# A change to a kernel

A Trainium2 kernel in raw Bass for eight cores. Each change is traced through the code before it is run; then its result is given, and at the end why.

## The inputs

From the reference program:

~~~python
D_MODEL = 1024
BATCH = 8
SEQ = 2048
DEPTH = 2
CHUNK = 128
A_GROUPS = 4
A_GROUP_DIM = 128
A_WIDTH = A_GROUPS * A_GROUP_DIM
B_HEADS = 4
B_HEAD_DIM = 64
B_VDIM = 2 * B_HEAD_DIM
B_WIDTH = B_HEADS * B_VDIM
Q_BLOCK = 128
C_WINDOWS = (2, 4, 8, 16)
C_GROUPS = len(C_WINDOWS)
C_GROUP_DIM = 128
C_WIDTH = C_GROUPS * C_GROUP_DIM
N_BRANCH = 3
BRANCH_WIDTH = 512
IN_A = 2 * A_WIDTH
IN_Q = B_HEADS * 2 * B_HEAD_DIM
IN_K = B_HEADS * 2 * B_HEAD_DIM
IN_V = B_WIDTH
IN_C = C_WIDTH
IN_G = N_BRANCH * D_MODEL
IN_TOTAL = IN_A + IN_Q + IN_K + IN_V + IN_C + IN_G
SPLITS = tuple(int(s) for s in np.cumsum([IN_A, IN_Q, IN_K, IN_V, IN_C]))
D_FF = -(-8 * D_MODEL // (3 * 256)) * 256
EPS = 1e-6
kernel_name = "hybrid_gated_gmlp_diffattn_pool_block"
def setup_inputs(seed: int = 0) -> dict:
    key = jax.random.key(seed)
    ks = jax.random.split(key, 24)
    f32 = jnp.float32
    nrm = lambda k, shape, scale: jax.random.normal(k, shape, f32) * scale
    gain = lambda k, shape: 1.0 + 0.05 * jax.random.normal(k, shape, f32)
    L = DEPTH
    return {
        "x": jax.random.normal(ks[0], (BATCH, SEQ, D_MODEL), f32),
        "norm_mix_pre": gain(ks[1], (L, D_MODEL)),
        "w_in": nrm(ks[2], (L, D_MODEL, IN_TOTAL), D_MODEL ** -0.5),
        "gmlp_norm_g": gain(ks[3], (L, A_WIDTH)),
        "gmlp_norm_b": nrm(ks[4], (L, A_WIDTH), 0.02),
        "gmlp_w_s": nrm(ks[5], (L, A_GROUPS, CHUNK, CHUNK), CHUNK ** -0.5),
        "gmlp_b_s": gain(ks[6], (L, A_GROUPS, CHUNK)),
        "lambda_q1": nrm(ks[7], (L, B_HEAD_DIM), 0.1),
        "lambda_k1": nrm(ks[8], (L, B_HEAD_DIM), 0.1),
        "lambda_q2": nrm(ks[9], (L, B_HEAD_DIM), 0.1),
        "lambda_k2": nrm(ks[10], (L, B_HEAD_DIM), 0.1),
        "diff_subln_g": gain(ks[11], (L, B_VDIM)),
        "pool_w": nrm(ks[12], (L, C_GROUPS, C_GROUP_DIM, C_GROUP_DIM), C_GROUP_DIM ** -0.5),
        "pool_scale": gain(ks[13], (L, C_WIDTH)),
        "w_branch": nrm(ks[14], (L, N_BRANCH, BRANCH_WIDTH, D_MODEL), BRANCH_WIDTH ** -0.5),
        "w_out": nrm(ks[15], (L, D_MODEL, D_MODEL), D_MODEL ** -0.5),
        "norm_mix_post": gain(ks[16], (L, D_MODEL)),
        "norm_ffn_pre": gain(ks[17], (L, D_MODEL)),
        "w_ffn_in": nrm(ks[18], (L, D_MODEL, 2 * D_FF), D_MODEL ** -0.5),
        "w_ffn_out": nrm(ks[19], (L, D_FF, D_MODEL), D_FF ** -0.5),
        "norm_ffn_post": gain(ks[20], (L, D_MODEL)),
    }
~~~

## The kernel

This version passes the check below. Parts that the changes do not touch are left out, as marked.

~~~python
import math
from contextlib import ExitStack
import numpy as np
import concourse.bass as bass
import concourse.mybir as mybir
from concourse.bass_utils import run_bass_kernel_spmd
F32 = mybir.dt.float32
BF16 = mybir.dt.bfloat16
AF = mybir.ActivationFunctionType
ALU = mybir.AluOpType
AX = mybir.AxisListType
D = 1024
S_LEN = 2048
DFF = 2816
EPS = 1e-6
# ... lines 16 to 21 stand in the diff
RING = (5, 6, 7)
# ... lines 23 to 28 left out
        self.at = {}
# ... lines 30 to 34 left out
        self.before = {}
        self.bank = {}
        self.last_in_bank = {}
        self.ring = list(RING)
    def inc(self, sem, key, by=1):
        self.n[sem] = self.n.get(sem, 0) + by
        self.at[sem, key] = self.n[sem]
        return self.sems[sem], by
    def ev(self, sem, key):
        if self.strict and (sem, key) not in self.at:
            raise KeyError((sem, key))
        return self.sems[sem], self.at.get((sem, key), 0)
    def take(self, key, bank=None, hold=False):
# ... lines 48 to 51 left out
        self.before[key] = self.last_in_bank.get(bank)
        self.last_in_bank[bank] = key
        self.bank[key] = bank
# ... lines 55 to 69 left out
    def wait_ge(self, sem, value):
        return self
    def then_inc(self, sem, value=1):
        return self
# ... lines 74 to 97 left out
    def dma_start(self, *a, **k):
        return self
# ... lines 100 to 103 left out
    def wait_ge(self, sem, value):
        if sem is None or value <= self.passed.get(sem.name, 0):
            return
        self.passed[sem.name] = value
        self.e.wait_ge(sem, value)
def key_chunks(H, qb):
    n = (H * 8 + qb + 1) * 128
    return [(a, min(1024, n - a)) for a in range(0, n, 1024)]
class Order:
    MM = 0.216
    LAG = 0.2
    GBPS = 0.28
    def __init__(self, first=None):
        self.first = first
        self.now = 0.0
        self.progress = 0.0
        self.paused = True
        self.pe = []
        self.n = 0
        self.order = {"act": [], "dve": [], "pool": [], "sp": []}
# ... lines 124 to 127 left out
        self.after = {}
        self.done = {}
# ... lines 130 to 139 left out
        self.gating = 0
        self.xr = 0
        self.label = {}
        self.att = None
# ... lines 144 to 147 left out
    def op(self, engine, label, dur, urgent, needs, mb=None, table=None):
        self.n += 1
        self.backlog[engine] += dur
        item = [engine, label, dur, urgent, self.n, mb, table, 0.0]
        missing = [x for x in needs if x not in self.done]
        for x in needs:
            if x in self.done:
                item[7] = max(item[7], self.done[x] + self.LAG)
        if missing:
            self.held[label] = [item, len(missing)]
            for x in missing:
                self.after.setdefault(x, []).append(label)
        else:
            self.able[engine].append(item)
        return label
    def happened(self, label, time):
        self.done[label] = time
# ... lines 165 to 183 left out
        engine, label, dur, urgent, n, mb, table, ready = item
# ... lines 185 to 204 left out
        while label not in self.done:
# ... lines 206 to 211 left out
        if block not in self.place:
# ... lines 213 to 218 left out
    def item(self, label, dur, needs=(), frees=None, hold=False, held=False):
# ... lines 220 to 237 left out
    def event(self, label, dur, needs, frees, then=None):
# ... lines 239 to 244 left out
    def there(self, needs, frees):
        if any(x not in self.done or self.done[x] + self.LAG > self.now for x in needs):
            return False
        if frees:
            was = self.release.get(self.ring[0])
            return was is None or (was in self.done and self.done[was] + self.LAG <= self.now)
        return True
# ... lines 252 to 261 left out
    def dense(self, label, dur, block, needs=(), frees=None, hold=False, held=False):
        self.use(block, label)
        if self.first:
            needs = list(needs) + [("load", self.place[block])]
        steps = 0
        self.run_events()
        while not self.there(needs, frees if not held else None):
            self.now += 0.1
            self.stall += 0.1
            steps += 1
            if steps > 3000:
                raise RuntimeError(("no end", label, needs, self.events[:3], list(self.held)[:5]))
            self.run_events()
        self.item(label, dur, needs, frees, hold, held)
        if not self.paused:
            self.progress += dur
# ... lines 278 to 280 left out
    def copy_out(self, key, engine=None):
# ... lines 282 to 286 left out
        label = ("SS", kind, s, t, which)
# ... lines 288 to 292 left out
    def tail(self, kind, s, t, then_h):
        def summed():
            last = kind == "f" and STAGES[s - 1][0] == 1
            for oc in range(8):
                n = None
                if kind == "f":
                    n = self.xr
                    self.xr += 1
                    x = self.op("sp", ("xr", s, t, oc, n), 0.1, 1, [self.label["xn", n - NXR]] if n >= NXR else [], mb=0.25)
                    self.label["xn", n] = ("xn", kind, s, t, oc, n)
                else:
                    x = ("xo", s, 0 if t == 0 else 1 if oc < 6 else oc - 4)
# ... lines 305 to 312 stand in the diff
                self.sums(kind, s, t, "x", [("sqx", kind, s, t, oc) for oc in range(8)], lambda: self.h(kind, s, t))
        self.sums(kind, s, t, "p", [("sq", kind, s, t, oc) for oc in range(8)], summed)
    def h(self, kind, s, t):
        for oc in range(8):
            self.op("dve", ("h", kind, s, t, oc), 0.78, 1, [("rs", kind, s, t, "x")])
    def attention(self, s, total):
        H = STAGES[s][1]
        qk = []
        for qb in range(8):
            for hh in range(4):
                u = qb * 4 + hh
                ch = key_chunks(H, qb)
                for c, (a, n) in enumerate(ch):
                    qk.append((u, c, a, n, c == len(ch) - 1))
# ... lines 327 to 333 stand in the diff
    def qk_needs(self):
        a = self.att
        u, c, first, n, last = a["qk"][a["i"]]
# ... lines 337 to 343 stand in the diff
            self.tr()
# ... lines 345 to 349 left out
    def qk(self):
        a = self.att
        s = a["s"]
        H = STAGES[s][1]
        needs = self.qk_needs()
        u, c, first, n, last = a["qk"][a["i"]]
        a["i"] += 1
        qb, h = u // 4, u % 4
        key = ("Q", s, h, qb // 4)
        needs.append(("ev", key))
        for t4 in range(first // 512, (first + n + 511) // 512):
            needs.append(("ev", ("K", s - 1 if H and t4 < 2 else s, h, t4 % 2)))
        if n > 512:
            halves = (0, 1)
# ... lines 364 to 367 left out
        label = ("qk", s, u, c)
# ... lines 369 to 382 left out
    def tr(self):
        a = self.att
        need, u, r, nb, last = a["tr"].pop(0)
        label = ("tr", a["s"], u, r, a["round"])
        wt = ("wt", a["s"], u, r, a["round"])
        self.item(label, 0.07 * nb, [need], wt)
        if last:
            self.happened(("taken", a["s"], u), self.now)
# ... lines 391 to 408 stand in the diff
            yt = ("yt", s, qb)
            self.event(yt, 0.4, [y], ("ye", s, qb), lambda: self.op("act", ("ye", s, qb), 0.7, 0, [("pe", yt)]))
    def finish_attention(self):
        a = self.att
        a["targets"] = [0.0 for x in a["targets"]]
        while a["i"] < len(a["qk"]) or a["tr"] or a["pv"] or any(e[0][0] == "yt" for e in self.events):
            self.run_events()
            self.now += 0.1
        self.att = None
    def proj(self, s, what, i, t):
        feature = what in ("K", "Q", "gu")
        key = (what, s, i, t) if feature else (what, s, i)
        t2 = t if feature else i // 4
        needs = [("h", "i", s, t2, 7) if s < 2 else ("h", "f", s - 1, t2, 7)]
# ... lines 423 to 428 left out
    def qkv(self, s):
# ... lines 430 to 446 left out
        for g in range(4):
# ... lines 448 to 455 stand in the diff
                G, U = ("FG", s, j, t), ("FU", s, j, t)
                th, gm, ga = ("th", G, i), ("gm", s, j, t, i), ("ga", s, j, t, i)
                self.label["t", i] = gm
                self.label["ga", s, j, t] = ga
                before = [self.label["t", i - 2]] if i >= 2 else []
                self.dense(G, 8 * self.MM, (s, "fin", j), need, gm)
                self.op("act", th, 0.62, 0, [("pe", G)] + before, table=("exp", "gelu"))
                self.op("dve", gm, 0.7, 0, [th])
# ... lines 464 to 480 stand in the diff
                key = self.proj(s, "gu", g, t)
                self.op("act", ("gelu", key), 0.62, 0, [("pe", key)], table=("gelu",))
        gbc = self.op("sp", ("gbc", s), 0.1, 0, [self.label["t", self.gating - 1]] if s else [], mb=0.5)
        def gv(ch):
            key = self.proj(s, "gv", ch, None)
            before = [("vn", s, ch - 2)] if ch >= 2 else []
# ... lines 487 to 489 left out
            before = [("pe", ("mx", s, ch - 2))] if ch >= 2 else []
# ... lines 491 to 513 left out
    def gate_group(self, s, dc, t, branch, G, B, blocks, done, needs):
        i = self.gating
        self.gating += 1
        self.label["t", i] = done
        before = [self.label["t", i - 2]] if i >= 2 else []
        th = ("th", G, i)
        self.dense(G, 8 * self.MM, blocks[0], (), th)
        self.op("act", th, 0.62, 0, [("pe", G)] + before, table=("exp", "gelu"))
        needs = needs()
        self.dense(B, 4 * self.MM, blocks[1], needs, done)
        return th
    def gates(self, s):
        self.force("SS")
        for dc in range(8):
# ... lines 528 to 543 left out
        for label in labels:
# ... lines 545 to 547 left out
    def merge(self, s):
        xo = [("pe", ("B", s, 7, 1, 2))]
        self.xr_before[s] = self.xr
        self.op("sp", ("xo", s, 0), 0.1, 1, xo, mb=2.0)
# ... lines 552 to 579 stand in the diff
        if self.first:
            for m, block in enumerate(self.first.loads):
                needs = []
# ... lines 583 to 589 stand in the diff
        self.first_norm(0, 1)
        self.force("SS")
        for s in range(4):
            self.qkv(s)
            if s == 0:
# ... lines 595 to 601 stand in the diff
                self.ffn_out(s)
            self.paused = True
# ... lines 604 to 613 stand in the diff
        while True:
# ... lines 615 to 622 left out
    for what in ("K", "V", "Q", "pp", "gv", "gu"):
# ... lines 624 to 627 left out
    for oc in range(8):
        for p in range(2):
            names["fout", oc, p] = 1408
    for dc in range(8):
# ... lines 632 to 637 left out
BLOCKS = {name: (i, n) for i, (name, n) in enumerate(block_sizes().items())}
# ... lines 639 to 645 stand in the diff
    lamd = dt_in("lam", [2, 256])
    wsTd = dt_in("wsT", [2, 128, 512])
    bsd = dt_in("bs", [2, 512])
    wpd = dt_in("wp", [2, 128, 512])
    trid = dt_in("tri", [128, 128])
# ... lines 651 to 659 stand in the diff
    V = sb("V", [128, 16, 512], BF16)
    QY = sb("QY", [128, 4, 1024], BF16)
    HB = sb("HB", [128, 2, 8, 1024], BF16)
    R6 = sb("R6", [128, 22528], BF16)
    R7 = sb("R7", [128, 8, 1024], F32)
    WS = sb("WS", [128, NSLOT, SLOT], BF16)
    PB = sb("PB", [128, 2, 2, 2048], BF16)
    WT = sb("WT", [128, 2, 512], BF16)
    XR = sb("XR", [128, NXR, 512], F32)
    TG = sb("TG", [128, 2, 512], F32)
    TM = sb("TM", [128, 2, 512], F32)
# ... lines 671 to 673 left out
    cols = sb("cols_s", [128, 2 * NCOL], F32)
    subc = sb("subc", [128, 2], F32)
    lamc = sb("lamc", [128, 2, 8], F32)
# ... lines 677 to 689 left out
    ps = es.enter_context(nc.psum_tensor("ps", [128, 8, 512], F32))
    names = [
        "pe_mm", "pe_half", "pe_ss", "pe_qk", "pe_tr", "pe_pv", "pe_yt",
        "act_copy", "act_th", "act_sc", "act_sq", "act_rs", "act_exp", "act_wt", "act_oc", "act_y", "act_ye", "act_gelu", "act_lam",
        "dve_const", "dve_copy", "dve_max", "dve_w", "dve_gm", "dve_ga", "dve_mac", "dve_mc", "dve_xn", "dve_h", "dve_bn",
# ... lines 695 to 701 stand in the diff
    ev, inc = C.ev, C.inc
    plan = Order(Order())
    order = plan.order
# ... lines 705 to 707 left out
    ub, yA, yC, pooled, mb = r6(0, 4), r6(8192, 4), r6(12288, 4), r6(16384, 4), r6(0, 8)
    zc = R6[:, 4096:8192].rearrange("p (c e) -> p c e", c=8)
    vall = R6[:, 20480:22528].bitcast(F32).rearrange("p (c e) -> p c e", c=2)
    xo0 = R6[:, 8192:16384].bitcast(F32).rearrange("p (c t) -> p c t", c=8)
    xo1 = R6[:, 16384:22528].bitcast(F32).rearrange("p (c t) -> p c t", c=6)
    gbc = TG
    lamb = TG[:].rearrange("p a b -> p (a b)")[:, 0:512].rearrange("p (l c) -> p l c", l=2)
    def bank(b):
        return ps[:, b, :]
    def tile_of(t):
        return slice(t * 512, (t + 1) * 512)
    def X(s):
        return HB[:, s % 2]
    def Y(s):
        return HB[:, 1 - s % 2]
    def h_buffer(kind, s):
# ... lines 724 to 730 stand in the diff
        return WS[:, plan.place[block] % NSLOT, :]
    def block_source(block):
        s, name = block[0], block_name(block)
# ... lines 734 to 741 stand in the diff
            block = plan.loads[m]
            src, n = block_source(block)
            if m >= NSLOT:
# ... lines 745 to 751 stand in the diff
# ... lines 752 to 758 left out
        def f(s, qb):
# ... lines 760 to 764 left out
            e.tensor_tensor(out=ff[:], in0=r1, in1=r1, op=ALU.mult).then_inc(*inc("pool_f", (s, qb, "rr")))
            g.wait_ge(*ev("pool_f", (s, qb, "rr")))
            e.tensor_tensor(out=ff[:], in0=ff[:], in1=ssq[:, qb % 2, :], op=ALU.mult).then_inc(*inc("pool_f", (s, qb, "ms")))
            g.wait_ge(*ev("pool_f", (s, qb, "ms")))
            e.tensor_scalar(out=ff[:], in0=ff[:], scalar1=1.0 / 128, scalar2=EPS, op0=ALU.mult, op1=ALU.add).then_inc(
# ... lines 770 to 774 left out
        def rst(s, ch):
# ... lines 776 to 778 left out
            e.tensor_scalar(out=r, in0=v, scalar1=EPS, scalar2=None, op0=ALU.add).then_inc(*inc("pool_rst", (s, ch, "eps")))
# ... lines 780 to 792 left out
    def sp_program(e):
        p = Waits(e)
# ... lines 795 to 808 stand in the diff
            p.wait_ge(*ev("dve_vn", (s, 7)))
# ... lines 810 to 832 stand in the diff
            else:
                p.wait_ge(*ev("dve_lam", (1, "s2")))
            l = STAGES[s][0]
            e.dma_start(out=gbc[:].rearrange("p a b -> p (a b)"), in_=bcd[l:l + 1, :].partition_broadcast(128)).then_inc(*inc("GBC", s, 16))
        e.dma_start(out=cols[:], in_=colsd).then_inc(*inc("COLS", 0, 16))
# ... lines 838 to 844 stand in the diff
        p.wait_ge(*ev("OUT1", (4, 7)))
    def pe_program(e):
        pe = Waits(e)
        def loaded(block):
            pe.wait_ge(*ev(f"WS{plan.place[block] % NSLOT}", block))
# ... lines 850 to 855 left out
        def hm_ready(s, t):
            pe.wait_ge(*ev("dve_h", ("i", s, t, 7) if s < 2 else ("f", s - 1, t, 7)))
# ... lines 858 to 872 left out
        def ffn_in(what, s, j, t):
            block = (s, "fin", j)
            pe.wait_ge(*ev("dve_h", ("o", s - 1, t, 7)))
            loaded(block)
# ... lines 877 to 883 stand in the diff
# ... lines 884 to 892 left out
            else:
# ... lines 894 to 900 stand in the diff
            else:
# ... lines 902 to 908 stand in the diff
                src = QY
                pe.wait_ge(*ev("act_ye", (s, 4 * t + 3)))
            else:
                w = slot(block)[:, 0:1024].rearrange("p (i k c) -> p i k c", i=2, k=4)[:, i // 2]
                src = yC if i else yA
                if i == 0:
                    pe.wait_ge(*ev("dve_ya", (s, 4 * t + 3)))
                else:
                    for g in range(4):
                        key = ("pw", s, g, t)
# ... lines 919 to 925 stand in the diff
            fs = slice((oc % 2) * 128, (oc % 2 + 1) * 128)
            group(("O", s, t, oc), [(w[:, kc, fs], mb[:, kc, tile_of(t)]) for kc in range(8)])
        def sums(kind, s, t, which):
            key = ("SS", kind, s, t, which)
            C.take(key)
            pe.wait_ge(*ev("act_sq", (kind, s, t, 7, which)))
# ... lines 932 to 968 left out
        def pool_w(s, g, t):
            key = ("pw", s, g, t)
            C.take(key)
            pe.wait_ge(*ev("WPL", STAGES[s][0]))
            pe.wait_ge(*ev("act_copy", ("pm", s, 4 * t + 3)))
            pe.wait_ge(*C.free(key))
            e.matmul(bank(C.bank[key]), wpl[:, g, :], pooled[:, g, tile_of(t)], start=True, stop=True).then_inc(*inc("pe_mm", key))
        def qk(s, u, c):
            H, qb, h = STAGES[s][1], u // 4, u % 4
            chunks = key_chunks(H, qb)
            first, n = chunks[c]
            halves = plan.by[s, u, c]
            key = ("Q", s, h, qb // 4)
            pe.wait_ge(*ev(plan.evac[key], key))
            for t4 in range(first // 512, (first + n + 511) // 512):
                key = ("K", s - 1 if H and t4 < 2 else s, h, t4 % 2)
                pe.wait_ge(*ev(plan.evac[key], key))
# ... lines 986 to 1050 left out
        what, s = key[0], key[1]
# ... lines 1052 to 1064 left out
        src = bank(C.bank[key])
        return src.rearrange("p (g t) -> p g t", g=4) if key[0] == "pm" else src
    def act_program(e):
        a = Waits(e)
        def run(sem, key, out, in_, func, scale=1.0, bias=0.0):
            e.activation(out=out, in_=in_, func=func, scale=scale, bias=bias).then_inc(*inc(sem, key))
# ... lines 1071 to 1084 left out
        def sc(kind, s, t, oc):
            key = ("F", s, oc, t, 1) if kind == "f" else ("O", s, t, oc)
            a.wait_ge(*ev("pe_mm", key))
            if kind == "f":
                a.wait_ge(*ev(f"ST{t}", ("o", s - 1)))
            run("act_sc", (kind, s, t, oc), R7[:, oc, tile_of(t)], bank(C.bank[key]), AF.Copy, 0.5)
            C.frees(key, "act_sc", (kind, s, t, oc))
        def sq(kind, s, t, oc):
            a.wait_ge(*ev("act_sc", (kind, s, t, oc)))
# ... lines 1094 to 1100 stand in the diff
        def rs(kind, s, t, which):
            key = ("SS", kind, s, t, which)
            a.wait_ge(*ev("pe_ss", key))
            if kind == "f" and which == "p":
                a.wait_ge(*ev("dve_ga", (s, 21, 1)))
            if kind == "o" and which == "p":
                a.wait_ge(*ev("dve_mc", (s, 7, 1)))
            run("act_rs", (kind, s, t, which, "ln"), TM[:, t, :], bank(C.bank[key]), AF.Ln, 1.0 / D, EPS)
            C.frees(key, "act_rs", (kind, s, t, which, "ln"))
            a.wait_ge(*ev("act_rs", (kind, s, t, which, "ln")))
            run("act_rs", (kind, s, t, which), TM[:, t, :], TM[:, t, :], AF.Exp, -0.5)
        def exp(s, u, c, comp):
            first, n = key_chunks(STAGES[s][1], u // 4)[c]
            halves = plan.by[s, u, c]
            par = u % 2
# ... lines 1116 to 1120 left out
            src = ps[:, 2 * comp + halves[0]:2 * comp + halves[-1] + 1, :].rearrange("p a b -> p (a b)")[:, 0:n]
            e.activation(out=PB[:, par, comp, first:first + n], in_=src, func=AF.Exp, bias=st[:, par, nm + comp:nm + comp + 1],
                         scale=1.0, accum_out=st[:, par, 8 + 2 * c + comp:9 + 2 * c + comp]).then_inc(*inc("act_exp", (s, u, c, comp)))
# ... lines 1124 to 1158 left out
        def gelu(key):
            what, s, i = key[0:3]
# ... lines 1161 to 1166 left out
                    a.wait_ge(*ev("dve_vn", (s, i - 2)))
# ... lines 1168 to 1177 stand in the diff
    def two_before(s, u, r):
        return rounds[round_of[s, u, r] - 2]
    def dve_program(e):
# ... lines 1181 to 1183 left out
        def stt(sem, key, out, in0, scalar, in1, op0, op1):
            e.scalar_tensor_tensor(out=out, in0=in0, scalar=scalar, in1=in1, op0=op0, op1=op1).then_inc(*inc(sem, key))
# ... lines 1186 to 1190 left out
        def lambdas():
            for l in range(2):
                v = lamb[:, l, :]
                d.wait_ge(*ev(f"LAM{l}", 0))
                tt("dve_lam", (l, "p1"), v[:, 0:64], v[:, 0:64], v[:, 64:128], ALU.mult)
                tt("dve_lam", (l, "p2"), v[:, 128:192], v[:, 128:192], v[:, 192:256], ALU.mult)
                d.wait_ge(*ev("dve_lam", (l, "p2")))
                e.reduce_sum(out=lamc[:, l, 2:3], in_=v[:, 0:64], axis=AX.X).then_inc(*inc("dve_lam", (l, "s1")))
                e.reduce_sum(out=lamc[:, l, 3:4], in_=v[:, 128:192], axis=AX.X).then_inc(*inc("dve_lam", (l, "s2")))
        def neg_lambda():
            d.wait_ge(*ev("act_lam", 0))
            for l in range(2):
                tt("dve_lam", (l, "d"), lamc[:, l, 6:7], lamc[:, l, 5:6], lamc[:, l, 4:5], ALU.subtract)
                d.wait_ge(*ev("dve_lam", (l, "d")))
                e.tensor_scalar(out=lamc[:, l, 0:1], in0=lamc[:, l, 6:7], scalar1=-lambda_init_fn(l), scalar2=None,
                                op0=ALU.add).then_inc(*inc("dve_lam", l))
# ... lines 1207 to 1226 left out
        def mg(s, dc, t, branch, i):
# ... lines 1228 to 1230 left out
            if branch == 0:
                out = R7[:, dc, tile_of(t)]
                if s and STAGES[s - 1][0] == 0:
                    d.wait_ge(*ev(f"ST{t}", ("f", s)))
                elif s:
                    d.wait_ge(*ev(f"OUT{t}", (s, 7)))
            else:
                out = TM[:, i % 2, :]
                if dc or t:
                    d.wait_ge(*ev("dve_mac", (s, dc, 0) if t else (s, dc - 1, 1)))
# ... lines 1241 to 1246 left out
        def mc(s, dc, t, i):
# ... lines 1248 to 1258 stand in the diff
            par = u % 2
            d.wait_ge(*ev("pe_qk", (s, u, c)))
            src = ps[:, 2 * comp + halves[0]:2 * comp + halves[-1] + 1, :].rearrange("p a b -> p (a b)")[:, 0:n]
            col = lambda k: st[:, par, k + comp:k + comp + 1]
            e.tensor_reduce(out=col(2 if c else 0), in_=src, axis=AX.X, op=ALU.max, negate=True).then_inc(
# ... lines 1264 to 1267 left out
        def weights(s, u):
# ... lines 1269 to 1292 left out
            d.wait_ge(*ev("dve_lam", l))
# ... lines 1294 to 1306 left out
        def xn(kind, s, t, oc, n):
            x = R7[:, oc, tile_of(t)]
            gcol = layer(kind, s) * NCOL + (8 if kind == "o" else 24) + oc
            d.wait_ge(*ev("act_rs", (kind, s, t, "p")))
            stt("dve_xn", (kind, s, t, oc, "f"), x, x, cols[:, gcol:gcol + 1], TM[:, t, :], ALU.mult, ALU.mult)
            if kind == "f":
                res = XR[:, n % NXR, :]
                d.wait_ge(*ev(f"XR{n % NXR}", n))
            elif t == 0:
                res = xo0[:, oc, :]
                d.wait_ge(*ev("XO0", s))
            elif oc < 6:
                res = xo1[:, oc, :]
                d.wait_ge(*ev("XO1", s))
            else:
                res = XR[:, oc - 6, :]
                d.wait_ge(*ev(f"XO{oc - 4}", s))
            d.wait_ge(*ev("dve_xn", (kind, s, t, oc, "f")))
# ... lines 1325 to 1327 left out
        def h(kind, s, t, oc):
            l = layer(kind, s)
            gcol = (l + 1) * NCOL if kind == "f" else l * NCOL + (16 if kind == "o" else 0)
            d.wait_ge(*ev("act_rs", (kind, s, t, "x")))
            stt("dve_h", (kind, s, t, oc), h_buffer(kind, s)[:, oc, tile_of(t)], R7[:, oc, tile_of(t)],
                cols[:, gcol + oc:gcol + oc + 1], TM[:, t, :], ALU.mult, ALU.mult)
        def bn(s, ch):
            d.wait_ge(*ev("act_gelu", ("gv", s, ch)))
            e.bn_stats(out=gst[:, ch % 2, 0:6], in_=vall[:, ch % 2, :]).then_inc(*inc("dve_bn", (s, ch, "s")))
            d.wait_ge(*ev("dve_bn", (s, ch, "s")))
            e.bn_aggr(out=gst[:, ch % 2, 6:8], in_=gst[:, ch % 2, 0:6]).then_inc(*inc("dve_bn", (s, ch)))
        def vn(s, ch):
# ... lines 1340 to 1347 left out
            elif ch == 0:
                d.wait_ge(*ev("dve_ws", STAGES[s][0]))
# ... lines 1350 to 1367 left out
        d.wait_ge(*ev("COLS", 0))
# ... lines 1369 to 1384 stand in the diff
        C.restart()
# ... lines 1386 to 1391 left out
    C.strict = True
# ... lines 1393 to 1426 left out
        for what, c0 in (("K", 1536), ("Q", 1024), ("gu", 0)):
            for b in range(2):
                put((what, b), wi[:, :, c0 + 256 * b:c0 + 256 * (b + 1)])
        for what, c0 in (("V", 2048), ("gv", 512), ("pp", 2560)):
# ... lines 1431 to 1434 left out
        for oc in range(8):
            for p in range(2):
                put(("fout", oc, p), wfo[:, 11 * p:11 * p + 11, oc * 128:(oc + 1) * 128])
        for dc in range(8):
# ... lines 1439 to 1446 left out
def _pack(inputs):
    f = lambda a: np.ascontiguousarray(np.asarray(a, dtype=np.float32))
    L = 2
    cols = np.zeros((128, L * NCOL), np.float32)
# ... lines 1451 to 1469 left out
def kernel(**inputs):
# ... lines 1471 to 1477 stand in the diff
~~~

## The check

Each version is built for the chip and then run in the instruction-level simulator with its race detector on. The run must end, and the outputs must be finite and agree with the reference within bounds. A version can fail by a data race, a semaphore race, a deadlock, NaN or inf, wrong values, a read of memory that it has not written, or a refusal by the build. The simulator fills memory that was never written with NaN and refuses most reads of bytes that still belong to an earlier tile.

## Change 1, to the kernel above

~~~diff
--- before.py
+++ after.py
@@ -16,6 +16,7 @@
 NSLOT = 4
 SLOT = 2048
 NXR = 3
+RESERVE = 24.0
 NCOL = 40
 C_WINDOWS = (2, 4, 8, 16)
 STAGES = [(0, 0), (0, 1), (1, 0), (1, 1)]
@@ -305,8 +306,8 @@
                 self.op("dve", ("xn", kind, s, t, oc, n), 1.5, 1, [("rs", kind, s, t, "p"), x])
                 if then_h:
                     self.op("act", ("sqx", kind, s, t, oc), 0.65, 1, [("xn", kind, s, t, oc, n)])
-                elif last:
-                    self.op("sp", ("out", s, t, oc), 0.1, 1, [("xn", kind, s, t, oc, n)], mb=0.25)
+                elif last and oc % 2:
+                    self.op("sp", ("out", s, t, oc), 0.1, 1, [("xn", kind, s, t, oc, n)], mb=0.5)
             if not last:
                 self.op("sp", ("store", kind, s, t), 0.1, 2, [("xn", kind, s, t, 7, n)], mb=2.0)
             if then_h:
@@ -327,7 +328,7 @@
         w = [q[3] + 400.0 for q in qk]
         cum, targets = 0.0, []
         for x in w:
-            targets.append((total - 24.0) * cum / sum(w))
+            targets.append((total - RESERVE) * cum / sum(w))
             cum += x
         self.att = {"s": s, "qk": qk, "targets": targets, "i": 0, "bank": [None, None], "alt": 0, "tr": [], "pv": [],
                     "round": 0, "start": self.progress}
@@ -337,7 +338,7 @@
         return [x for x in (a["bank"] if n > 512 else [a["bank"][a["alt"]]]) if x]
     def attention_step(self):
         a = self.att
-        if a["pv"] and self.there([a["pv"][0][0]], None):
+        if a["pv"] and self.there(self.pv_needs(), None):
             self.pv()
             return True
         if a["tr"] and len(a["pv"]) < 2 and self.there([a["tr"][0][0]], True):
@@ -391,18 +392,18 @@
         self.op("act", wt, 0.15 + 0.115 * nb, 0, [("pe", label)])
         a["pv"].append((wt, u, r, nb, last, a["round"]))
         a["round"] += 1
+    def pv_needs(self):
+        need, u, r, nb, last, rnd = self.att["pv"][0]
+        return [need] + ([("y", self.att["s"], u // 4 - 1)] if u % 4 == 0 and r == 0 and u else [])
     def pv(self):
         a = self.att
         s = a["s"]
+        needs = self.pv_needs()
         need, u, r, nb, last, rnd = a["pv"].pop(0)
         label = ("pv", s, u, r, rnd)
-        needs = [need]
         qb = u // 4
-        if u % 4 == 0 and r == 0 and ("last", s, qb - 1) in self.label:
-            needs.append(("y", s, qb - 1))
         self.item(label, 0.07 * nb, needs)
         if last and u % 4 == 3:
-            self.label["last", s, qb] = label
             o = self.op("act", ("oc", s, qb), 2.0, 1, [("pe", label)])
             f = self.op("pool", ("f", s, qb), 3.2, 0, [o])
             y = self.op("act", ("y", s, qb), 1.4, 0, [f])
@@ -448,8 +449,9 @@
             for t in range(2):
                 kq("Q", g, t)
     def ffn_in(self, s):
-        for j in range(22):
-            for t in range(2):
+        first = 4 if s == 4 else 0
+        for j, t in [(j, t) for t in range(2) for j in range(first)] + [(j, t) for j in range(first, 22) for t in range(2)]:
+            if True:
                 i = self.gating
                 self.gating += 1
                 need = [("h", "o", s - 1, t, 7)]
@@ -464,17 +466,20 @@
                 self.dense(U, 8 * self.MM, (s, "fin", j), need, ga)
                 self.op("dve", ga, 0.7, 0, [gm, ("pe", U)])
     def ffn_out(self, s):
-        order = [(oc, t) for oc in range(8) for t in range(2)] if s < 4 else [(oc, t) for t in range(2) for oc in range(8)]
+        both = 8 if s < 4 else 3
+        order = [(oc, t) for oc in range(both) for t in range(2)] + [(oc, t) for t in range(2) for oc in range(both, 8)]
         for oc, t in order:
             sc = ("sc", "f", s, t, oc)
             for p in range(2):
-                block = (s, "fout", oc, p) if s < 4 else (s, "fout", oc, p, t)
+                block = self.fout_block(s, oc, p, t)
                 need = [self.label["ga", s, 21, t]]
                 self.dense(("F", s, oc, t, p), 11 * self.MM, block, need, sc, hold=p == 0, held=p == 1)
             self.op("act", sc, 0.62, 0, [("pe", ("F", s, oc, t, 1))])
             self.op("act", ("sq", "f", s, t, oc), 0.65, 1, [sc])
             if oc == 7:
                 self.tail("f", s, t, s < 4 and STAGES[s - 1][0] == 0)
+    def fout_block(self, s, oc, p, t):
+        return (s, "fout", oc, p, t) if s == 4 and oc >= 3 else (s, "fout", oc, p)
     def gmlp_pool(self, s):
         for g in range(4):
             for t in range(2):
@@ -552,28 +557,39 @@
         self.op("sp", ("xo", s, 1), 0.1, 1, xo, mb=1.5)
         self.op("sp", ("xo", s, 2), 0.1, 1, xo, mb=0.25)
         self.op("sp", ("xo", s, 3), 0.1, 1, xo, mb=0.25)
-        for dc in range(8):
-            for t in range(2):
-                i = self.gating
-                G, B = ("G", s, dc, t, 1), ("B", s, dc, t, 1)
-                mc = ("mc", s, dc, t, i)
-                th = self.gate_group(s, dc, t, 1, G, B, ((s, "C", dc), (s, "C", dc)), mc, lambda: [("ye", s, 4 * t + 3)])
-                self.op("dve", mc, 1.5, 0, [th, ("pe", B)])
-                self.label["mc", s, dc, t] = mc
-    def out_proj(self, s):
-        for t in range(2):
-            for oc in range(8):
-                key = ("O", s, t, oc)
-                sc = ("sc", "o", s, t, oc)
-                self.dense(key, 8 * self.MM, (s, "out", oc // 2), [self.label["mc", s, 7, t]], sc)
-                self.op("act", sc, 0.62, 0, [("pe", key)])
-                self.op("act", ("sq", "o", s, t, oc), 0.65, 1, [sc])
-                if oc == 7:
-                    self.tail("o", s, t, True)
+        if s == 3:
+            order = [(dc, t) for t in range(2) for dc in range(8)]
+        else:
+            order = [(4 * g + k, t) for g in range(2) for t in range(2) for k in range(4)]
+        for n, (dc, t) in enumerate(order):
+            if n == 4:
+                self.finish_attention()
+                self.paused = True
+            if s == 3 and n == 8:
+                self.out_proj(s, 0)
+            block = self.pass_of(s, "C", dc, t)
+            i = self.gating
+            G, B = ("G", s, dc, t, 1), ("B", s, dc, t, 1)
+            mc = ("mc", s, dc, t, i)
+            th = self.gate_group(s, dc, t, 1, G, B, (block, block), mc, lambda: [("ye", s, 4 * t + 3)])
+            self.op("dve", mc, 1.5, 0, [th, ("pe", B)])
+            self.label["mc", s, dc, t] = mc
+    def pass_of(self, s, what, i, t):
+        return (s, what, i, t) if s == 3 else (s, what, i)
+    def out_proj(self, s, t):
+        for oc in range(8):
+            key = ("O", s, t, oc)
+            sc = ("sc", "o", s, t, oc)
+            self.dense(key, 8 * self.MM, self.pass_of(s, "out", oc // 2, t), [self.label["mc", s, 7, t]], sc)
+            self.op("act", sc, 0.62, 0, [("pe", key)])
+            self.op("act", ("sq", "o", s, t, oc), 0.65, 1, [sc])
+            if oc == 7:
+                self.tail("o", s, t, True)
     def first_norm(self, half, t):
         before = [("h", "i", half - 1, t, 7)] if half else []
         for oc in range(8):
-            x = self.op("sp", ("x0", half, t, oc), 0.1, 0 if half == 0 else 3, before, mb=0.25)
+            if oc % 2 == 0:
+                x = self.op("sp", ("x0", half, t, oc // 2), 0.1, 0 if half == 0 else 3, before, mb=0.5)
             self.op("act", ("sqx", "i", half, t, oc), 0.65, 1, [x])
         self.sums("i", half, t, "x", [("sqx", "i", half, t, oc) for oc in range(8)], lambda: self.h("i", half, t))
     def build(self):
@@ -583,7 +599,7 @@
                 if m >= NSLOT:
                     needs = [("pe", self.first.block_item[self.first.loads[m - NSLOT]])]
                 elif m:
-                    needs = [("x0", 0, 0, 7)]
+                    needs = [("x0", 0, 0, 2)]
                 self.op("pool", ("load", m), 0.56, -1, needs, mb=BLOCKS[block_name(block)][1] / 2048.0)
         self.pe.append(("start",))
         self.first_norm(0, 0)
@@ -595,7 +611,7 @@
                 self.first_norm(1, 0)
                 self.first_norm(1, 1)
             ffn = 88 * 8 * self.MM + 16 * 22 * self.MM if s else 0.0
-            self.attention(s, ffn + 16 * 24 * self.MM)
+            self.attention(s, ffn + (16 * 24 + 4 * 12) * self.MM)
             self.paused = False
             if s:
                 self.ffn_in(s)
@@ -604,10 +620,10 @@
             self.gmlp_pool(s)
             self.paused = False
             self.gates(s)
-            self.paused = True
-            self.finish_attention()
             self.merge(s)
-            self.out_proj(s)
+            if s < 3:
+                self.out_proj(s, 0)
+            self.out_proj(s, 1)
         self.ffn_in(4)
         self.ffn_out(4)
         self.force("SS")
@@ -639,7 +655,7 @@
 def build_program():
     nc = bass.Bass("TRN2", target_bir_lowering=False)
     dt_in = lambda name, shape: nc.dram_tensor(name, shape, F32, kind="ExternalInput").ap()
-    xTd = dt_in("xT", [D, S_LEN])
+    xTd = dt_in("xT", [4, 128, 8, 512])
     wd = dt_in("wblk", [2, len(BLOCKS), 128, SLOT])
     colsd = dt_in("cols", [128, 2 * NCOL])
     bcd = dt_in("bc", [2, 1024])
@@ -651,9 +667,9 @@
     identd = dt_in("ident", [128, 128])
     maskd = dt_in("mask", [128, 128])
     pmd = dt_in("pm", [128, 12 * 128])
-    outd = nc.dram_tensor("outT", [D, S_LEN], F32, kind="ExternalOutput").ap()
-    xmd = [nc.dram_tensor(f"xm{l}", [D, S_LEN], F32).ap() for l in range(2)]
-    x1d = nc.dram_tensor("x1", [D, S_LEN], F32).ap()
+    outd = nc.dram_tensor("outT", [4, 128, 8, 512], F32, kind="ExternalOutput").ap()
+    xmd = [nc.dram_tensor(f"xm{l}", [4, 128, 8, 512], F32).ap() for l in range(2)]
+    x1d = nc.dram_tensor("x1", [4, 128, 8, 512], F32).ap()
     es = ExitStack()
     sb = lambda name, shape, dt: es.enter_context(nc.sbuf_tensor(name, shape, dt))
     KT = sb("KT", [128, 4, S_LEN], BF16)
@@ -695,7 +711,7 @@
         "dve_vn", "dve_ya", "dve_lam", "dve_ws", "dve_carry",
         "pool_f", "pool_rst",
         "XO0", "XO1", "XO2", "XO3", "ST0", "ST1", "OUT0", "OUT1", "COLS", "GBC", "LAM0", "LAM1", "TRI", "IDENT", "MASK", "PM", "WST", "WPL", "ROWS",
-    ] + [f"WS{i}" for i in range(NSLOT)] + [f"XR{i}" for i in range(NXR)] + [f"X{t}{c}" for t in range(2) for c in range(8)]
+    ] + [f"WS{i}" for i in range(NSLOT)] + [f"XR{i}" for i in range(NXR)] + [f"X{t}{c}" for t in range(2) for c in range(4)]
     sems = {n: es.enter_context(nc.semaphore(n)) for n in names}
     es.enter_context(nc.allow_low_precision("bf16 matmul operands, fp32 accumulation"))
     C = Counts(sems)
@@ -724,7 +740,7 @@
         return X(s) if kind in ("o", "i") else Y(s)
     def tokens(kind, s, t):
         half = s if kind == "i" else STAGES[s if kind == "o" else s - 1][1]
-        return slice(half * 1024 + t * 512, half * 1024 + (t + 1) * 512)
+        return half * 2 + t
     def layer(kind, s):
         return 0 if kind == "i" else STAGES[s if kind == "o" else s - 1][0]
     def slot(block):
@@ -734,8 +750,8 @@
         l = STAGES[s - 1][0] if block[1] in ("fin", "fout") else STAGES[s][0]
         b, n = BLOCKS[name]
         return wd[l, b, :, 0:n], n
-    def x_rows(dram, oc, tk):
-        return dram[oc * 128:(oc + 1) * 128, tk]
+    def x_rows(dram, oc, tk, n=1):
+        return dram[tk, :, oc:oc + n, :]
     def pool_program(e):
         g = Waits(e)
         def load(m):
@@ -745,7 +761,7 @@
                 key = plan.block_item[plan.loads[m - NSLOT]]
                 g.wait_ge(*(ev("pe_half", key) if key[0] == "F" and key[4] == 0 else ev("pe_mm", key)))
             elif m:
-                g.wait_ge(*ev("X07", 0))
+                g.wait_ge(*ev("X02", 0))
             e.dma_start(out=WS[:, m % NSLOT, 0:n], in_=src).then_inc(*inc(f"WS{m % NSLOT}", block, 16))
         def tables(l):
             if l:
@@ -795,14 +811,15 @@
         def x0(half, t, oc):
             if half:
                 p.wait_ge(*ev("dve_h", ("i", 0, t, 7)))
-            e.dma_start(out=R7[:, oc, tile_of(t)], in_=x_rows(xTd, oc, tokens("i", half, t))).then_inc(*inc(f"X{t}{oc}", half, 16))
+            e.dma_start(out=R7[:, 2 * oc:2 * oc + 2, tile_of(t)], in_=x_rows(xTd, 2 * oc, tokens("i", half, t), 2)).then_inc(
+                *inc(f"X{t}{oc}", half, 16))
         def xr(s, t, oc, n):
             if n >= NXR:
                 p.wait_ge(*ev("dve_xn", ("n", n - NXR)))
             p.wait_ge(*ev("dve_xn", ("o", s - 1, 1, 7)))
             p.wait_ge(*ev(f"ST{t}", ("o", s - 1)))
             src = x_rows(xmd[layer("f", s)], oc, tokens("f", s, t))
-            e.dma_start(out=XR[:, n % NXR, :], in_=src).then_inc(*inc(f"XR{n % NXR}", n, 16))
+            e.dma_start(out=XR[:, n % NXR, :], in_=src[:, 0, :]).then_inc(*inc(f"XR{n % NXR}", n, 16))
         def xo(s, k):
             l, half = STAGES[s]
             p.wait_ge(*ev("pe_mm", ("B", s, 7, 1, 2)))
@@ -810,23 +827,23 @@
             if l:
                 p.wait_ge(*ev("ST0", ("f", 1 + half)))
                 p.wait_ge(*ev("ST1", ("f", 1 + half)))
-            src = (x1d if l else xTd).rearrange("(c p) t -> p c t", p=128)
+            src = x1d if l else xTd
             if k == 0:
-                e.dma_start(out=xo0, in_=src[:, :, tokens("o", s, 0)]).then_inc(*inc("XO0", s, 16))
+                e.dma_start(out=xo0, in_=src[tokens("o", s, 0)]).then_inc(*inc("XO0", s, 16))
             elif k == 1:
-                e.dma_start(out=xo1, in_=src[:, 0:6, tokens("o", s, 1)]).then_inc(*inc("XO1", s, 16))
+                e.dma_start(out=xo1, in_=src[tokens("o", s, 1), :, 0:6, :]).then_inc(*inc("XO1", s, 16))
             else:
                 if s and plan.xr_before[s]:
                     p.wait_ge(*ev("dve_xn", ("n", plan.xr_before[s] - 1)))
-                e.dma_start(out=XR[:, k - 2, :], in_=src[:, 4 + k, tokens("o", s, 1)]).then_inc(*inc(f"XO{k}", s, 16))
+                e.dma_start(out=XR[:, k - 2, :], in_=src[tokens("o", s, 1), :, 4 + k, :]).then_inc(*inc(f"XO{k}", s, 16))
         def store(kind, s, t):
             p.wait_ge(*ev("dve_xn", (kind, s, t, 7)))
             dst = xmd[layer(kind, s)] if kind == "o" else x1d
-            e.dma_start(out=dst.rearrange("(c p) t -> p c t", p=128)[:, :, tokens(kind, s, t)],
-                        in_=R7[:, :, tile_of(t)]).then_inc(*inc(f"ST{t}", (kind, s), 16))
+            e.dma_start(out=dst[tokens(kind, s, t)], in_=R7[:, :, tile_of(t)]).then_inc(*inc(f"ST{t}", (kind, s), 16))
         def out(s, t, oc):
             p.wait_ge(*ev("dve_xn", ("f", s, t, oc)))
-            e.dma_start(out=x_rows(outd, oc, tokens("f", s, t)), in_=R7[:, oc, tile_of(t)]).then_inc(*inc(f"OUT{t}", (s, oc), 16))
+            e.dma_start(out=x_rows(outd, oc - 1, tokens("f", s, t), 2), in_=R7[:, oc - 1:oc + 1, tile_of(t)]).then_inc(
+                *inc(f"OUT{t}", (s, oc), 16))
         def gbc_load(s):
             if s:
                 p.wait_ge(*ev("dve_gm", (s, 21, 1)))
@@ -838,7 +855,7 @@
         work = {"x0": x0, "xr": xr, "xo": xo, "store": store, "out": out, "gbc": gbc_load}
         for n, (name, *args) in enumerate(order["sp"]):
             work[name](*args)
-            if n == 15:
+            if n == 7:
                 for l in range(2):
                     e.dma_start(out=lamb[:, l, :], in_=lamd[l:l + 1, :].partition_broadcast(128)).then_inc(*inc(f"LAM{l}", 0, 16))
         p.wait_ge(*ev("OUT0", (4, 7)))
@@ -877,7 +894,7 @@
             w = slot(block).rearrange("p (a k c) -> p a k c", a=2, k=8)[:, 0 if what == "FG" else 1]
             group((what, s, j, t), [(w[:, kc, :], Y(s)[:, kc, tile_of(t)]) for kc in range(8)])
         def ffn_out(s, oc, t, part):
-            block = (s, "fout", oc, part) if s < 4 else (s, "fout", oc, part, t)
+            block = plan.fout_block(s, oc, part, t)
             loaded(block)
             key = ("F", s, oc, t, 1)
             if part == 0:
@@ -894,7 +911,7 @@
                 mm.then_inc(*inc("pe_mm", key))
                 C.close(key)
         def gate(s, dc, t, i):
-            block = (s, "C", dc) if i == 1 else (s, "G02", dc)
+            block = plan.pass_of(s, "C", dc, t) if i == 1 else (s, "G02", dc)
             loaded(block)
             if i == 1:
                 w = slot(block)[:, 0:1024].rearrange("p (k c) -> p k c", k=8)
@@ -902,7 +919,7 @@
                 w = slot(block).rearrange("p (i k c) -> p i k c", i=2, k=8)[:, i // 2]
             group(("G", s, dc, t, i), [(w[:, kc, :], X(s)[:, kc, tile_of(t)]) for kc in range(8)])
         def branch(s, dc, t, i):
-            block = (s, "C", dc) if i == 1 else (s, "B02", dc)
+            block = plan.pass_of(s, "C", dc, t) if i == 1 else (s, "B02", dc)
             loaded(block)
             if i == 1:
                 w = slot(block)[:, 1024:1536].rearrange("p (k c) -> p k c", k=4)
@@ -919,7 +936,7 @@
                         pe.wait_ge(*ev(plan.evac[key], key))
             group(("B", s, dc, t, i), [(w[:, wc, :], src[:, wc, tile_of(t)]) for wc in range(4)])
         def out_proj(s, t, oc):
-            block = (s, "out", oc // 2)
+            block = plan.pass_of(s, "out", oc // 2, t)
             loaded(block)
             pe.wait_ge(*ev("dve_mc", (s, 7, t)))
             w = slot(block).rearrange("p (k c) -> p k c", k=8)
@@ -1094,7 +1111,7 @@
             run("act_sq", (kind, s, t, oc, "p"), h_buffer(kind, s)[:, oc, tile_of(t)], R7[:, oc, tile_of(t)], AF.Square)
         def sqx(kind, s, t, oc):
             if kind == "i":
-                a.wait_ge(*ev(f"X{t}{oc}", s))
+                a.wait_ge(*ev(f"X{t}{oc // 2}", s))
             else:
                 a.wait_ge(*ev("dve_xn", (kind, s, t, oc)))
             run("act_sq", (kind, s, t, oc, "x"), h_buffer(kind, s)[:, oc, tile_of(t)], R7[:, oc, tile_of(t)], AF.Square)
@@ -1168,10 +1185,13 @@
             run("act_gelu", key, out, bank(C.bank[key]), AF.Gelu)
             C.frees(key, "act_gelu", key)
         work = {"ev": evac, "th": th, "sc": sc, "sq": sq, "sqx": sqx, "rs": rs, "exp": exp, "wt": wt, "oc": oc, "y": y, "ye": ye, "gelu": gelu}
-        a.wait_ge(*ev("dve_lam", (1, "s2")))
-        run("act_lam", 0, lamc[:, :, 4:6], lamc[:, :, 2:4], AF.Exp)
         a.wait_ge(*ev("dve_const", "sub"))
+        first = True
         for name, *args in order["act"]:
+            if name == "exp" and first:
+                first = False
+                a.wait_ge(*ev("dve_lam", (1, "s2")))
+                run("act_lam", 0, lamc[:, :, 4:6], lamc[:, :, 2:4], AF.Exp)
             work[name](*args)
     rounds = [label[1:4] for label in plan.pe if label[0] == "tr"]
     round_of = {k: i for i, k in enumerate(rounds)}
@@ -1248,11 +1268,17 @@
             key = ("B", s, dc, t, 1)
             d.wait_ge(*ev("act_th", ("G", s, dc, t, 1)))
             d.wait_ge(*ev("pe_mm", key))
-            d.wait_ge(*ev("dve_mac", (s, dc, t)))
+            if (dc, t) == (0, 0):
+                d.wait_ge(*ev("dve_mac", (s, 0, 0)))
+            else:
+                d.wait_ge(*ev("dve_mac", (s, 7, 1)))
+            if ("dve_mc", ("n", i - 2)) in C.at:
+                d.wait_ge(*ev("dve_mc", ("n", i - 2)))
             stt("dve_gm", ("n", i), TM[:, i % 2, :], TG[:, i % 2, :], 1.0, bank(C.bank[key]), ALU.add, ALU.mult)
             C.frees(key, "dve_gm", ("n", i))
             d.wait_ge(*ev("dve_gm", ("n", i)))
             tt("dve_mc", (s, dc, t), mb[:, dc, tile_of(t)], TM[:, i % 2, :], R7[:, dc, tile_of(t)], ALU.add)
+            C.at["dve_mc", ("n", i)] = C.at["dve_mc", (s, dc, t)]
         def row_max(s, u, c, comp):
             first, n = key_chunks(STAGES[s][1], u // 4)[c]
             halves = plan.by[s, u, c]
@@ -1369,16 +1395,18 @@
         for l in range(2):
             e.tensor_scalar(out=subc[:, l:l + 1], in0=cols[:, l * NCOL + 36:l * NCOL + 37], scalar1=1.0 - lambda_init_fn(l), scalar2=None,
                             op0=ALU.mult).then_inc(*inc("dve_const", "sub" if l else "sub0"))
-        lambdas()
-        neg_lambda()
         done = 0
         for name, *args in order["dve"]:
             if name == "max" and done == 0:
+                lambdas()
                 spatial(0)
                 done = 1
-            if done == 1 and name == "max" and args[0] == 2:
+            if name == "w" and done == 1:
+                neg_lambda()
+                done = 2
+            if done == 2 and name == "max" and args[0] == 2:
                 spatial(1)
-                done = 2
+                done = 3
             work[name](*args)
     idle = Idle()
     for _ in range(2):
@@ -1471,7 +1499,9 @@
     x = np.asarray(inputs["x"], dtype=np.float32)
     shared = _pack(inputs)
     nc = build_program()
-    in_maps = [dict(shared, xT=np.ascontiguousarray(x[b].T)) for b in range(8)]
+    tiles = lambda a: np.ascontiguousarray(a.reshape(4, 512, 8, 128).transpose(0, 3, 2, 1))
+    in_maps = [dict(shared, xT=tiles(x[b])) for b in range(8)]
     res = run_bass_kernel_spmd(nc, in_maps, core_ids=list(range(8)))
-    out = np.stack([np.asarray(res.results[b]["outT"]).T for b in range(8)], axis=0)
+    whole = lambda a: np.asarray(a).reshape(4, 128, 8, 512).transpose(0, 3, 2, 1).reshape(S_LEN, D)
+    out = np.stack([whole(res.results[b]["outT"]) for b in range(8)], axis=0)
     return np.ascontiguousarray(out.astype(np.float32))
~~~

### Trace

1. The diff, in order.
- `RESERVE = 24.0` replaces a literal.
- The `out` operation is issued only for odd `oc`.
- `pv_needs` now feeds `attention_step` and `pv`.
- `ffn_in(4)` orders j = 0..3 by t. `ffn_out` and `fout_block` reorder stage 4.
- `merge` runs groups of four dc per t. At s = 3 it runs all of t = 0, then `out_proj(3, 0)`, then t = 1. Blocks at s = 3 gain a t.
- `finish_attention` moves after the fourth merge group.
- `first_norm` loads pairs, with `X{t}{c}` for c < 4. The pool load waits on `X02`.
- DRAM tensors become `[4,128,8,512]`, and `tokens`, `x_rows`, `xr`, `xo`, `store` and `out` follow.
- The lambda loads move to n == 7. `lambdas`, `neg_lambda` and the Exp of `lamc` move later.
- `mc` gets new waits on `dve_mac` and on `("n", i - 2)`.
- The host packs and unpacks tiles.

2. DRAM layout. The host runs `a.reshape(4, 512, 8, 128).transpose(0, 3, 2, 1)`, so entry [k,p,c,t] is x[512k+t, 128c+p]. `tokens` gives half*2+t, the same 512-token tile. `x0` with oc = 0 moves `xTd[k,:,0:2,:]`, shape [128,2,512], into `R7[:,0:2,tile]`, the same shape. With oc = 3 it moves chunks 6 and 7. `xr` has `src[:, 0, :]`, [128,512]. `xo` k = 1 takes 0:6, and k = 2, 3 take `4 + k` = 6, 7. The inverse transpose `(0, 3, 2, 1)` gives [4,512,8,128]. The layout is consistent.

3. `out`. For oc = 1 it writes chunks 0:2, for oc = 7 chunks 6:8. It waits on `dve_xn` of the odd chunk. Is the even chunk covered? Both `xn` need the same `rs`, and the even one is created first with equal urgency. The final waits are `OUT0` and `OUT1` at key (4,7), the last increment of each stream, and that key still exists. A wait on the full total avoids the shared-semaphore trap named in the Trainium skill's DMA page.

4. First loads. `sqx` waits on `X{t}{oc // 2}`: oc = 0 and 1 give X00, oc = 7 gives X03. The plan uses `("x0", 0, 0, 2)` and the code `X02`, so they match. SP's first eight entries are expected to be the two tiles of half 0, and n == 7 issues the lambda loads after them.

5. Lambda. Can the moved chain close a cycle? DVE runs `lambdas()` before its first `max`. ACT waits on `dve_lam (1,"s2")` before its first `exp`, and an `exp` needs a `max`. DVE runs `neg_lambda` before its first `w`, waiting on `act_lam`, which ACT issues ahead of that first `exp`. The order is lambdas, max, act_lam, exp, w. The `gbc` load waits on `(1,"s2")` because `lamb` lies in TG. The first `vn` waits on `dve_ws`, which `spatial(0)` produces right after `lambdas`; `spatial(0)` already stood at the first `max` in the passing version, so the first `vn` likely still comes behind it and does not keep `lambdas` away. No cycle shows.

6. `mc` and TM. The first `mc` of a stage, (0,0), waits only on mac (s,0,0), while mac (s,7,1) may still be reading TM. Is it the same half? The branch-2 product takes TM at `i % 2`. If the gates alternate branches 0 and 2, its index is the last before merge, so the first `mc` has the other parity. The loop of `gates` is left out, so that rests on the alternation. The second `mc` takes the branch-2 half and waits on (s,7,1). Later ones wait on `("n", i - 2)`, the previous reader of that half. The new alias is set in DVE order, so for the third `mc` of a stage it exists.

7. `out_proj(3, 0)` at n = 8. PE waits on `dve_mc (3,7,0)`. It reads `mb[:, kc, tile_of(0)]`, and all eight t = 0 results are issued before that key. `sc` writes `R7[:, oc, tile 0]`, while the remaining `mc` read tile 1. `sq` writes tile 0 of X(3), while the remaining gates read tile 1. The data are disjoint.

8. The tail of that projection. After eight `sq`, `self.tail("o", s, t, True)` creates the sum and then `rs`. The ACT code, not in the diff, says:
`if kind == "o" and which == "p": a.wait_ge(*ev("dve_mc", (s, 7, 1)))`
before it writes `TM[:, t, :]`. In the old order every `mc` of stage 3 preceded `out_proj(3, 0)` in issue, so this wait needed nothing behind it. Now (3,7,1) is the last of eight t = 1 groups planned after the projection.

9. Where does `rs(o,3,0,p)` stand in ACT's queue? Each remaining group has 8 + 4 matmuls, 12 * 0.216 = 2.6 us, so eight take about 21 us. The last `sc` and `sq` take 0.62 + 0.65 us plus lags of 0.2 us. The sum is a planned event, and `dense` calls `run_events()` on each entry, so it becomes possible about 2 us into the t = 1 groups. ACT's steady load there is one `th` of 0.62 us per 2.6 us, so it has gaps for `rs`. The planned order should therefore be `th` for perhaps dc 0 or 1, `rs(o,3,0,p)`, then `th` for the rest.

10. Does the cycle close? ACT stops at `rs` until `dve_mc (3,7,1)`. That `mc` has `d.wait_ge(*ev("act_th", ("G", s, dc, t, 1)))` with dc = 7, t = 1. Its `th` stands behind `rs` on ACT. The Trainium skill's PSUM page says ScalarE's queue is strict FIFO, so it cannot pass. ACT waits for DVE and DVE for ACT.

11. Could the planner hold `rs` back? It would need a dependency on mc (3,7,1). The label of that `mc` contains its gating index and is stored only when the last group is planned, after `out_proj(3, 0)`. The body of `sums` is left out and the diff does not edit it. The old order never required such a need. Another possible escape is an event delayed past the eighth group, which the 21 us of planned PE work makes unlikely. Removing the wait would leave `rs` writing TM half 0 beside live `mc` products, so the wait itself is not spurious.

12. Block names. `(3, "C", dc, t)` and `(3, "out", i, t)` go through `block_name`, which is left out. If it does not drop t for these names, `BLOCKS[name]` fails while building. The printed lines do not decide it. For `fout`, `fout_block` serves planner and PE alike: at s = 4 one block serves both t for oc < 3, otherwise one per t.

13. Other order changes. `ffn_in(4)` still ends with (21,1), so the `ga` wait in `rs` for kind f stays behind all its producers. Merge's first four groups use t = 0 and need only `ye (s,3)`, while the t = 1 groups come after `finish_attention`. `pv_needs` names `("y", s, qb - 1)` before the first round of a new query block, a stricter test than before.

14. Weighing. Layout, paired loads, lambda order and the TM guards hold. The one conflict seen is the unchanged wait of `rs` on mc (3,7,1) against the new early `out_proj(3, 0)`. It stops ACT once `rs` is planned before the last t = 1 `th`, which the planned times favour. Unseen parts of `sums` could avert it, and unseen `block_name` could fail sooner. The forecast is a hang in stage 3's merge, with ACT at `rs` and DVE at `mc`.

Verdict before the run: it deadlocks (chance of passing: 24 in 100).

### Result

The version deadlocked.

~~~text
DeadlockException: Deadlock detected!
simulate(): machine quiescent with 5 timeline(s) still parked — deadlock:
  Core 0: DVE waits for ACT, ACT waits for DVE.
  Core 0: DVE is stuck at I-24850 (EventSemaphore, just before kernel.py:1205): act_rs (Sem111) is 52 and must be >= 54. ACT I-19688 (Activation, kernel.py:1087) would add 1, but comes 1 instruction after I-19687, where ACT is stuck; 11 more instructions would add to it.
  Core 0: ACT is stuck at I-19687 (EventSemaphore, just before kernel.py:1087): dve_mc (Sem126) is 57 and must be >= 64. DVE I-24863 (TensorTensor, kernel.py:1203) would add 1, but comes 13 instructions after I-24850, where DVE is stuck; 6 more instructions would add to it.
  Core 0: PE is stuck at I-13882 (EventSemaphore, just before kernel.py:871): act_rs (Sem111) is 52 and must be >= 53. ACT I-19688 (Activation, kernel.py:1087) would add 1, but comes 1 instruction after I-19687, where ACT is stuck; 11 more instructions would add to it.
  Core 0: SP is stuck at I-26606 (EventSemaphore, just before kernel.py:842): dve_xn (Sem127) is 192 and must be >= 208. DVE I-24851 (TensorScalarPtr, kernel.py:1205) would add 1, but comes 1 instruction after I-24850, where DVE is stuck; 63 more instructions would add to it.
  Core 0: PL is stuck at I-26322 (EventSemaphore, just before kernel.py:765): pe_mm (Sem100) is 1028 and must be >= 1030. PE I-13890 (Matmult, kernel.py:871) would add 1, but comes 8 instructions after I-13882, where PE is stuck; 123 more instructions would add to it.
~~~

## Trying a fix

Step 8 names the wait; the closing edge differs from step 10. ACT stands before the Ln of `rs("o", 3, 0, "p")`, needing `dve_mc` 64 = 4 * 16, key (3,7,1). The count 57 is 48 + 8 + 1. DVE stands at an `xn` of that tile, needing `act_rs` 54, while seven `mc` follow it. `self.out_proj(s, 0)` at n == 8 put this tail ahead of them. The wait guards `TM`, which live `mc` products share. The repair tried here gives the tail separate storage. `PB` has no planned use after stage 3's attention, which ends at n == 4. A smaller `TM` split would leave the same slip in `ffn_in(4)`: group (1,0) has an odd index, so its `gm` likely writes half 1 beside `rs("o", 3, 1, ...)`.

~~~diff
--- before.py
+++ after.py
@@ -742,4 +742,6 @@
         half = s if kind == "i" else STAGES[s if kind == "o" else s - 1][1]
         return half * 2 + t
+    def root(kind, s, t):
+        return PB[:, 0, t, 0:1024].bitcast(F32) if kind == "o" and s == 3 else TM[:, t, :]
     def layer(kind, s):
         return 0 if kind == "i" else STAGES[s if kind == "o" else s - 1][0]
@@ -1121,10 +1123,10 @@
             if kind == "f" and which == "p":
                 a.wait_ge(*ev("dve_ga", (s, 21, 1)))
-            if kind == "o" and which == "p":
+            if kind == "o" and s < 3 and which == "p":
                 a.wait_ge(*ev("dve_mc", (s, 7, 1)))
-            run("act_rs", (kind, s, t, which, "ln"), TM[:, t, :], bank(C.bank[key]), AF.Ln, 1.0 / D, EPS)
+            run("act_rs", (kind, s, t, which, "ln"), root(kind, s, t), bank(C.bank[key]), AF.Ln, 1.0 / D, EPS)
             C.frees(key, "act_rs", (kind, s, t, which, "ln"))
             a.wait_ge(*ev("act_rs", (kind, s, t, which, "ln")))
-            run("act_rs", (kind, s, t, which), TM[:, t, :], TM[:, t, :], AF.Exp, -0.5)
+            run("act_rs", (kind, s, t, which), root(kind, s, t), root(kind, s, t), AF.Exp, -0.5)
         def exp(s, u, c, comp):
             first, n = key_chunks(STAGES[s][1], u // 4)[c]
@@ -1335,5 +1337,5 @@
             gcol = layer(kind, s) * NCOL + (8 if kind == "o" else 24) + oc
             d.wait_ge(*ev("act_rs", (kind, s, t, "p")))
-            stt("dve_xn", (kind, s, t, oc, "f"), x, x, cols[:, gcol:gcol + 1], TM[:, t, :], ALU.mult, ALU.mult)
+            stt("dve_xn", (kind, s, t, oc, "f"), x, x, cols[:, gcol:gcol + 1], root(kind, s, t), ALU.mult, ALU.mult)
             if kind == "f":
                 res = XR[:, n % NXR, :]
@@ -1357,5 +1359,5 @@
             d.wait_ge(*ev("act_rs", (kind, s, t, "x")))
             stt("dve_h", (kind, s, t, oc), h_buffer(kind, s)[:, oc, tile_of(t)], R7[:, oc, tile_of(t)],
-                cols[:, gcol + oc:gcol + oc + 1], TM[:, t, :], ALU.mult, ALU.mult)
+                cols[:, gcol + oc:gcol + oc + 1], root(kind, s, t), ALU.mult, ALU.mult)
         def bn(s, ch):
             d.wait_ge(*ev("act_gelu", ("gv", s, ch)))
~~~

`rs` of stage 3 no longer touches `TM`, so its wait on later `mc` can go and DVE's `xn` is released. `PB[:, 0, t, 0:1024]` gives 512 float32 values, needs no new space, and ACT has already passed the last `wt`, hence the last transpose. PE waits for `dve_mc` (3,7,1) before `ffn_in(4)`, which orders reuse of `TM`. Risks are unseen uses of `PB` and unseen waits in `gm`, `ga` and `th` under the new stage-4 order. Chance of passing: 77 in 100.

The patched version passed the check.

The run confirms the cure in the simulator; the patched version was not run on a chip. The early projection is kept and stages 0 to 2 keep their wait. "`rs` of stage 3 no longer touches `TM`" is too wide: `root` moves only kind "o", while `rs("f", 3, ...)` still writes `TM`. That `PB` is free, and that `gm` would write half 1, lean on left-out lines; no run tested the latter alone.

## Why change 1 failed

The deciding rule comes from the Trainium skill's PSUM page: ScalarE and VectorE queues are strict FIFO, so a wait can be met only by work that does not stand behind it or behind something that needs it. Before the change every `mc` of a stage was planned before its `out_proj`, which kept the wait in `rs` harmless. With in-order queues a chip would hang too; not run.

The trace in hindsight. The forecast of a deadlock was right, and steps 8 to 10 decided it: the unchanged `dve_mc` wait against the early projection. Step 14 is false in "DVE at `mc`": DVE stands before an `xn`, with the remaining `mc` work behind it. Step 10 sent the cycle through `act_th`. That `th` probably is behind `rs`, but the printed cycle is the shorter `rs`–`xn` one, and the trace never placed `xn` in DVE's queue. Step 9's estimate fits: one t = 1 group had passed. The result settles step 11's doubt about `sums`, since ACT stands at `rs`, and step 12's about `block_name`, since the program was built. Step 13 checked the `ga` wait for `ffn_in(4)` but not which half of `TM` its early groups would use. Steps 4, 6, 9, 11 and 12 leaned on left-out lines or expectation.

To carry over. When a planner moves work ahead of other work, recheck each unchanged wait in the moved work, and list what both in-order queues place between that wait and its producer, including the consumers of the waiting operation.
